# A change to a kernel

A Trainium2 kernel in raw Bass. Each change is traced through the code before it is run; then its result is given, and at the end why.

## The inputs

From the reference program:

~~~python
D_MODEL = 1024
BATCH = 1
SEQ = 512
DEPTH = 1
DEC_BATCH = 8
DEC_SEQ = 1
PAST_LEN = 4096
PAGE_SIZE = 128
HG_HEADS = 8
HG_FDIM = 64
HG_IDIM = 64
HG_W = HG_HEADS * HG_FDIM
HG_IW = HG_HEADS * HG_IDIM
RET_HEADS = 4
RET_DK = 128
RET_DV = 128
RET_QW = RET_HEADS * RET_DK
RET_VW = RET_HEADS * RET_DV
D_FF = 2816
CONV_W = 3
PLE_DIM = 256
CHUNK = 64
ROPE_BASE = 10000.0
EPS = 1e-6
IN_SPLITS = (HG_W, HG_W, HG_IW, HG_IW, RET_QW, RET_QW, RET_VW, RET_VW, D_MODEL, D_MODEL)
IN_COLS = 2 * HG_W + 2 * HG_IW + 2 * RET_QW + 2 * RET_VW + 2 * D_MODEL
kernel_name = 'hybrid_hgrn2_retention_convffn_step'
_drawn_inputs = setup_inputs
def setup_inputs(seed: int = 0) -> dict:
    key = jax.random.key(seed)
    ks = jax.random.split(key, 24)
    def nrm(k, shape, scale):
        return jax.random.normal(k, shape, jnp.float32) * scale
    def gain(k, shape):
        return 1.0 + 0.05 * jax.random.normal(k, shape, jnp.float32)
    return {
        'x_prompt': nrm(ks[0], (BATCH, SEQ, D_MODEL), 1.0),
        'x_sample': nrm(ks[1], (DEC_BATCH, DEC_SEQ, D_MODEL), 1.0),
        'state_hgrn': nrm(ks[2], (DEPTH, DEC_BATCH, HG_HEADS, HG_FDIM, HG_IDIM), 0.5),
        'state_ret': nrm(ks[3], (DEPTH, DEC_BATCH, RET_HEADS, RET_DK, RET_DV), 1.0),
        'state_conv': nrm(ks[4], (DEPTH, DEC_BATCH, CONV_W - 1, D_FF), 1.0),
        'p_prompt': nrm(ks[5], (DEPTH, BATCH, SEQ, PLE_DIM), 1.0),
        'p_sample': nrm(ks[6], (DEPTH, DEC_BATCH, DEC_SEQ, PLE_DIM), 1.0),
        'lb_logits': nrm(ks[7], (DEPTH + 1, HG_W), 0.5),
        'w_in': nrm(ks[8], (DEPTH, D_MODEL, IN_COLS), D_MODEL ** -0.5),
        'g_mix': gain(ks[9], (DEPTH, D_MODEL)),
        'g_hg_out': gain(ks[10], (DEPTH, HG_IW)),
        'g_ret_out': gain(ks[11], (DEPTH, RET_VW)),
        'w_br_hg': nrm(ks[12], (DEPTH, HG_IW, D_MODEL), HG_IW ** -0.5),
        'w_br_ret': nrm(ks[13], (DEPTH, RET_VW, D_MODEL), RET_VW ** -0.5),
        'w_out': nrm(ks[14], (DEPTH, D_MODEL, D_MODEL), D_MODEL ** -0.5),
        'g_ffn': gain(ks[15], (DEPTH, D_MODEL)),
        'w_up': nrm(ks[16], (DEPTH, D_MODEL, 2 * D_FF), D_MODEL ** -0.5),
        'conv_w': nrm(ks[17], (DEPTH, CONV_W, D_FF), CONV_W ** -0.5),
        'conv_b': nrm(ks[18], (DEPTH, D_FF), 0.01),
        'w_down': nrm(ks[19], (DEPTH, D_FF, D_MODEL), D_FF ** -0.5),
        'g_ple': gain(ks[20], (DEPTH, D_MODEL)),
        'w_ple': nrm(ks[21], (DEPTH, PLE_DIM, D_MODEL), PLE_DIM ** -0.5),
        'w_ple_gate': nrm(ks[22], (DEPTH, D_MODEL, D_MODEL), D_MODEL ** -0.5),
        'g_final': gain(ks[23], (D_MODEL,)),
    }
def setup_inputs(seed=0):
    import zlib
    import numpy as np
    out = dict(_drawn_inputs(seed))
    spreads = {}
    factors = {'g_hg_out': 3.11, 'g_ret_out': 3.579, 'conv_b': 8.0, 'g_ple': 26.488}
    for name, (base, spread) in spreads.items():
        noise = np.random.default_rng([zlib.crc32(name.encode()), seed]).standard_normal(out[name].shape)
        drawn = base * np.exp(spread * noise) if base else spread * noise
        out[name] = __import__('jax').numpy.asarray(drawn.astype(out[name].dtype))
    for name, factor in factors.items():
        out[name] = (out[name] * factor).astype(out[name].dtype)
    return out
~~~

## The kernel

This version passes the check below. Parts that the changes do not touch are left out, as marked.

~~~python
import concourse.bass as bass
from concourse import mybir
from contextlib import ExitStack
NT = 512
NS = 8
TT = NT + NS
HT = TT // 2
DM = 1024
DC = DM // 128
CH = 128
NCH = NT // CH
LV = 7
FF = 2816
FC = FF // 128
PD = 256
EPS = 1e-6
WMAX = FC // 2 * 128
# ... lines 18 to 20 left out
SIZE = dict(A=1024, V=1024, B=1024, C=1024, D=1024, E=1024, F=1024, G=WMAX, H=1280)
M_B, M_C, M_F, M_G = 3, 19, 35, 36
L_C, L_F, L_S, L_H, L_Y = 8, 16, 18, 24, 26
MERGES = LV + 1
class Steps:
    def __init__(self, eng, sem, after=None):
        self.eng, self.sem, self.base, self.k, self.it, self.per = eng, sem, 0, 0, 0, 0
        self.after = after
    def loop(self, it, per):
        self.base, self.k, self.it, self.per = self.base + self.k, 0, it, per
    def end(self, rounds):
        assert self.k == self.per, (self.k, self.per)
        self.base, self.k, self.it, self.per = self.base + rounds * self.per, 0, 0, 0
# ... lines 34 to 39 left out
def hybrid_layer(nc, x_prompt, x_sample, state_hgrn, state_ret, state_conv, p_prompt, p_sample,
# ... lines 41 to 44 left out
    fp, fr, u32 = mybir.dt.float32, mybir.dt.float32r, mybir.dt.uint32
    ALU, ACT = mybir.AluOpType, mybir.ActivationFunctionType
    MUL, ADD, SUB = ALU.mult, ALU.add, ALU.subtract
# ... lines 48 to 54 left out
    xt_dram = nc.dram_tensor("x_transposed", [128, DC, TT], fp).ap()
    vs_dram = nc.dram_tensor("sample_values", [2, NS, 512], fp).ap()
    base = (nc.sbuf_base + 31) // 32 * 32
    def at(name, shape, off, dt=fp):
        size = 4
        for n in shape[1:]:
            size *= n
        assert off + size <= 212832, (name, off + size)
        return nc.alloc_sbuf_tensor_at(name, shape, dt, offset=base + off)
    class Region:
        def __init__(self, start, stop):
            self.at, self.stop = start, stop
        def __call__(self, name, shape, dt=fp):
# ... lines 68 to 70 left out
            t = at(name, shape, self.at, dt)
            self.at += (size + 31) // 32 * 32
            assert self.at <= self.stop, (name, self.at, self.stop)
            return t
    r = Region(0, 33792)
    raw = [r(f"raw{i}", [128, WMAX]) for i in range(2)]
    whi = [r(f"whi{i}", [128, WMAX], fr) for i in range(2)]
    wlo = [r(f"wlo{i}", [128, WMAX], fr) for i in range(2)]
    r = Region(33792, 49152)
    NCST = consts.shape[1]
    CST0 = r.at
    cst = r("cst", [128, NCST])
    msk = r("msk", [128, LV * 64], u32)
    ones128 = r("ones128", [128, 128])
    ones1024 = r("ones1024", [128, 128])
# ... lines 86 to 88 left out
    ssx = r("ssx", [128, 8])
    ot = r("ot", [128, 512])
    ident = cst[:, offs["ident"]:offs["ident"] + 128]
    blk64 = cst[:, offs["blk64"]:offs["blk64"] + 128]
    headsel = cst[:, offs["headsel"]:offs["headsel"] + 2]
    cosT = cst[:, offs["cos"]:offs["cos"] + TT]
    sinT = cst[:, offs["sin"]:offs["sin"] + TT]
    decay = cst[:, offs["decay"]:offs["decay"] + 512]
    qdec = cst[:, offs["qdec"]:offs["qdec"] + 512]
    kdec = cst[:, offs["kdec"]:offs["kdec"] + 4]
    g128 = cst[:, offs["g128"]:offs["g128"] + 4]
    gam = cst[:, offs["gam"]:offs["gam"] + 4]
    r = Region(49152, 49152 + 33280)
    xah = r("xah", [128, DC, TT], fr)
    xal = r("xal", [128, DC, TT], fr)
    XA_END = 82432
    r = Region(XA_END, 212832)
    G0 = r.at
# ... lines 107 to 109 left out
    G1 = r.at
# ... lines 111 to 117 left out
    AG0 = r.at
    ghg = r("ghg", [128, 4, TT])
    AR0 = r.at
    kr = r("kr", [128, 4, TT])
    vr = r("vr", [128, NCH, 512])
    v8r = r("v8r", [NS, 512])
    grt = r("grt", [128, 4, TT])
    vst = r("vst", [128, 512])
    tl = [None] + [r(f"tl{i}", [128, 4, CH >> i]) for i in range(1, LV + 1)]
    sbd = r("sbd", [128, 4, 128])
    qz = r("qz", [128, 2, NS])
    sq = r("sq", [128, 512])
    rs = r("rs", [128, 512])
    vb = r("vb", [128, 1024])
    ks8 = r("ks8", [128, 8])
    qs8 = r("qs8", [128, 8])
    sqs = r("sqs", [128, 16])
    rss = r("rss", [128, 16])
    smp = r("smp", [128, 2, NS])
    one = r("one", [128, 1])
    T0 = r.at
# ... lines 139 to 141 left out
    r = Region(T0, r.at)
# ... lines 143 to 147 left out
    ktk = at("ktk", [128, 512], r.at)
    sgf = r("sgf", [128, TT])
    rst = r("rst", [128, 4, 128])
    ss = at("ss", [128, 8, 64], r.at)
    zq = [at(f"zq{i}", [128, 4, 2, CH // 2], o)
          for i, o in enumerate((T0 + 10400, r.at + 2048, r.at - 2048, T0 + 3 * TT * 4))]
    rsm = r("rsm", [128, 8, 128])
    r = Region(G0, 212832)
    xtok = at("xtok", [128, 5, DM], G1)
    xnr = r("xnr", [128, 5, DM])
    dg = r("dg", [NS, NS])
    vrow = r("vrow", [128, 2, 128])
    xstg = at("xstg", [128, DC, TT], AR0)
    xsm = at("xsm", [128, DC, NS], AR0 + 16640 + 2048)
    gab = at("gab", [128, 2 * DC, TT], G1)
    assert G1 + 16 * TT * 4 <= AG0
    ahh = at("ahh", [128, 4, TT], G0 + 4 * TT * 4, fr)
    ahl = at("ahl", [128, 4, TT], G0, fr)
    arh = at("arh", [128, 4, TT], G0 + 8 * TT * 4, fr)
    arl = at("arl", [128, 4, TT], AG0, fr)
    A0, B0, H0 = 49152, 49152 + 91520, 49152 + 91520 + 33280
    r = Region(A0, B0)
    ach = r("ach", [128, FC, TT], fr)
    acl = r("acl", [128, FC, TT], fr)
    r = Region(B0, H0)
    xbh = r("xbh", [128, DC, TT], fr)
    xbl = r("xbl", [128, DC, TT], fr)
# ... lines 175 to 181 left out
    F0 = r.at
# ... lines 183 to 186 left out
    cs = at("cs", [128, FC, 10], H0 + 16640)
    stT = at("stT", [128, FC, 16], A0 + 40000)
    strow = at("strow", [16, FF], A0 + 48000)
    csr = at("csr", [10, FF], F0)
    r = Region((CST0 + 4 * offs["cos"] + 31) // 32 * 32, CST0 + 4 * NCST + 4 * LV * 64)
    pxh = r("pxh", [128, 2, TT], fr)
    pxl = r("pxl", [128, 2, TT], fr)
    r = Region(A0, B0)
    ptok = at("ptok", [128, 5, PD], F0)
# ... lines 196 to 202 left out
    with ctx:
        def sem(name):
            return ctx.enter_context(nc.semaphore(name))
        acc = [ctx.enter_context(nc.psum_tensor(f"acc{i}", [128, 2, 512], fp)) for i in range(2)]
        lvb = ctx.enter_context(nc.psum_tensor("lvb", [128, 2, 512], fp))
        ob = ctx.enter_context(nc.psum_tensor("ob", [128, 512], fp))
        mb = ctx.enter_context(nc.psum_tensor("mb", [128, 512], fp))
# ... lines 210 to 219 left out
        misc_full = sem("misc_full")
# ... lines 221 to 225 left out
        set_up = sem("set_up")
# ... lines 227 to 244 left out
        v_full = sem("v_full")
        v_taken = sem("v_taken")
        smp_staged = sem("smp_staged")
        staged = sem("staged")
        outer_ready = sem("outer_ready")
        vst_ready = sem("vst_ready")
        sq_ready = sem("sq_ready")
        o_free = sem("o_free")
        a_done = sem("a_done")
        ss_loaded = sem("ss_loaded")
        vs_stored = sem("vs_stored")
        vb_loaded = sem("vb_loaded")
# ... lines 257 to 298 left out
        def parts(sec, k, it, per=4):
            return it * per + (SEC[sec][1] + k)
        def tidx(sec, k, it, per=4):
# ... lines 302 to 308 left out
        def state(h2):
            return sbd[64 * h2:64 * h2 + 64, :, 64 * h2:64 * h2 + 64]
# ... lines 311 to 388 left out
        def _(pe):
            def taken():
                pe.sem_inc(pe_passed, 1)
# ... lines 392 to 424 left out
            mm.then_inc(misc_full, 1)
# ... lines 426 to 437 left out
            pe.matmul(mb[:, 0:NS], ones1024[0:NS, :], dg[0:NS, 0:NS], start=True, stop=True).then_inc(misc_full, 1)
            def vectors():
# ... lines 440 to 442 left out
                pe.transpose(mb[:, 48:136], vrow[0:88, 1, :], ident[0:88, 0:88]).then_inc(misc_full, 1)
# ... lines 444 to 481 left out
            def scores(use, it):
                levels = [l for l in (2 * use, 2 * use + 1) if l < LV]
                pe.wait_ge(zq_ready, it * LV + (levels[-1] + 1))
# ... lines 485 to 506 left out
            with pe.Fori(0, 4) as it:
# ... lines 508 to 518 left out
                mm.then_inc(misc_full, 1)
# ... lines 520 to 526 left out
                for h in range(8):
                    mm = pe.matmul(ob[64 * (h % 2):64 * (h % 2) + 64, (h // 2) * 128:(h // 2 + 1) * 128],
                                   vst[:, h * 64:(h + 1) * 64], sfull[:, h, :], start=False, stop=h >= 6)
                mm.then_inc(o_ready, 1)
                for h in range(8):
                    mm = pe.matmul(mb[64 * (h % 2):64 * (h % 2) + 64, (h // 2) * 64:(h // 2 + 1) * 64],
                                   khat[:, h * 64:(h + 1) * 64], vst[:, h * 64:(h + 1) * 64],
                                   start=True, stop=True)
                mm.then_inc(misc_full, 1)
                def head_squares():
                    pe.wait_ge(sq_ready, it + 1)
                    wait_misc(M_B, 2, it, 4)
                    pe.matmul(mb[:], blk64, sq[:], start=True, stop=True).then_inc(misc_full, 1)
# ... lines 540 to 546 left out
                for b in range(NS):
                    for h2 in range(2):
                        mm = pe.matmul(mb[64 * h2:64 * h2 + 64, b:b + 1], ss[:, b, :], qz[:, h2, b:b + 1],
                                       start=True, stop=True)
                mm.then_inc(misc_full, 1)
            pe.wait_ge(v_taken, 17)
            with pe.Fori(0, 4) as it:
# ... lines 554 to 570 left out
                for h in range(4):
                    out = ob[:, h * 128:(h + 1) * 128]
# ... lines 573 to 576 left out
                for h in range(4):
                    mm = pe.matmul(mb[:, h * 128:(h + 1) * 128], ktk[:, h * 128:(h + 1) * 128],
                                   vst[:, h * 128:(h + 1) * 128], start=True, stop=True)
                mm.then_inc(misc_full, 1)
                product("C", 2, it, 0, 2, range(4), 0, xah, xal, last=False)
                pe.wait_ge(sq_ready, it + 5)
                wait_misc(M_C, 1, it, 4)
                pe.matmul(mb[:], ones128[:], sq[:], start=True, stop=True).then_inc(misc_full, 1)
                product("C", 2, it, 0, 2, range(4, 8), 4, xah, xal, first=False, wait_unit=False)
                wait_misc(M_C, 2, it, 4)
                pe.wait_ge(smp_staged, it + 5)
                pe.wait_ge(rsm_ready, it + 1)
                for b in range(NS):
                    for r in range(2):
                        rows = slice(64 * r, 64 * r + 64)
                        mm = pe.matmul(mb[rows, b:b + 1], rsm[:, b, rows], qs8[:, b:b + 1], start=True, stop=True)
                mm.then_inc(misc_full, 1)
# ... lines 594 to 596 left out
                pe.matmul(mb[:, 0:8], blk64, sqs[:, 0:8], start=True, stop=True)
                pe.matmul(mb[:, 8:16], ones128[:], sqs[:, 8:16], start=True, stop=True).then_inc(misc_full, 1)
# ... lines 599 to 605 left out
            for j in range(2):
                pe.transpose(ob[:, j * NS:(j + 1) * NS], ptok[0:NS, 4, j * 128:(j + 1) * 128], ident[0:NS, 0:NS])
# ... lines 608 to 623 left out
            for j in range(FC):
                mm = pe.transpose(mb[:, j * 16:(j + 1) * 16], strow[:, j * 128:(j + 1) * 128],
                                  ident[0:16, 0:16])
            mm.then_inc(misc_full, 1)
# ... lines 628 to 690 left out
            token_sums(tg, True).then_inc(misc_full, 1)
            y_tile(7, 7)
        @block.scalar
        def _(act):
# ... lines 695 to 697 left out
            def taken():
                act.sem_inc(act_passed, 1)
            def hi(sec, k, it, size=None):
                act.wait_ge(raw_loaded[k % 2], it * 64 + 32 * ((SEC[sec][0] + k) // 2 + 1))
                n = size or SIZE[sec]
                act.activation(whi[k % 2][:, 0:n], raw[k % 2][:, 0:n], ACT.Copy).then_inc(hi_ready, 1)
# ... lines 704 to 712 left out
            act.dma_start(cst[:, 0:offs["cos"]], consts[:, 0:offs["cos"]]).then_inc(ident_loaded, 16)
            act.wait_ge(set_up, 4)
            act.activation(ssx[:, 5:6], eps[:], ACT.Sqrt)
            for q, i in enumerate((4, 0, 1, 2, 3)):
                n = 128 if i < 4 else NS
                act.wait_ge(x_loaded[i], 16)
                act.activation(xnr[0:n, i, :], xtok[0:n, i, :], ACT.Square,
                               accum_out=ssx[0:n, i:i + 1]).then_inc(x_sq, 1)
# ... lines 721 to 723 left out
            act.dma_start(cst[:, offs["cos"]:], consts[:, offs["cos"]:]).then_inc(const_loaded, 16)
# ... lines 725 to 727 left out
            act.activation(xah[:, :, NT:TT], xsm[:], ACT.Copy).then_inc(xa_hi, 1)
            for j in range(DC):
                act.wait_ge(x_tile, j + 1)
                act.activation(xah[:, j, 0:NT], x_bank(j), ACT.Copy,
# ... lines 732 to 747 left out
            def branch_hi(t, it, n):
                act.wait_ge(a_done, it + (n + 1))
                taken()
                act.activation(chunk(t, it), m4(ot[:]), ACT.Copy).then_inc(ah_hi, 1)
            def pad_queries(l, it):
                act.wait_ge(prep, it * 8 + (l + 1))
                if l >= 4:
                    act.wait_ge(sc_full, it * LV + (l - 3))
                taken()
                hb = 1 << l
                for p in range(2):
                    rows = slice(64 * p, 64 * p + 64)
                    src = lq[l % 4][rows].rearrange("k c (b two h) -> k c b two h", two=2, h=hb)[:, :, :, 1, :]
                    dst = zq[l % 4][rows, :, p, :].rearrange("k c (b h) -> k c b h", h=hb)
                    ins = act.activation(dst, src, ACT.Copy)
                ins.then_inc(zq_ready, 1)
            for it in range(2):
                for k in range(4):
                    done("V", k, it)
                    ahead("V", k, it)
                    if k % 2 == 0:
                        act.wait_ge(v_full, it * 4 + (k + 1))
                        act.activation(two(hiT[:]), ps2(0), ACT.Copy).then_inc(acc_free[0], 1)
                    else:
                        act.activation(two(sg[1][:]), ps2(1), ACT.Sigmoid).then_inc(sig_ready, 1)
                        act.wait_ge(v_full, it * 4 + (k + 1))
                        taken()
                        cols = slice(it * 256 + 128 * (k // 2), it * 256 + 128 * (k // 2) + 128)
                        act.activation(vhg[:, :, cols], m4(lvb[:, 0, :]), ACT.Copy).then_inc(v_taken, 1)
                        act.wait_ge(v_full, it * 4 + (k + 2))
# ... lines 778 to 784 stand in the diff
            act.dma_start(vs_dram[0], v8h[:]).then_inc(vs_stored, 16)
            def hgrn_chunk(it, last=False):
                act.wait_ge(misc_full, it * 4 + (M_B - 2))
                taken()
                act.activation(vst[:], vhg[:, it, :], ACT.Copy).then_inc(vst_ready, 1)
                act.wait_ge(ss_stored, it * 16 + 16)
                act.wait_ge(misc_full, it * 4 + M_B)
                taken()
                act.dma_start(ss[:], state_hgrn[0].rearrange("b (c two) k v -> (two k) c b v", two=2)[:, it])\
                    .then_inc(ss_loaded, 16)
                for k, scale in ((0, 1.0), (1, KSCALE)):
                    done("B", k, it)
                    ahead("B", k, it)
                    act.wait_ge(rot_done, it * 2 + (k + 1))
                    for a, b in ((0, 64), (64, 0)):
                        act.activation(two(xs[k][a:a + 64, :]), ps2(k, b, b + 64), ACT.Copy,
                                       scale=scale).then_inc(swapped, 1)
                    if k == 0:
                        act.wait_ge(vs_stored, 16)
                        for h2 in range(2):
                            v = vs_dram[0, :, bass.ds(it * 128 + 64 * h2, 64)]
                            act.dma_start(vb[64 * h2:64 * h2 + 64, 0:512].rearrange("k (b v) -> k b v", b=NS),
                                          v.unsqueeze(0).broadcast_to([64, NS, 64])).then_inc(vb_loaded, 16)
                        for l in range(4, LV):
                            pad_queries(l, it)
                    else:
                        act.wait_ge(misc_full, it * 4 + (M_B + 1))
                        act.activation(khat[:], mb[:], ACT.Copy).then_inc(misc_free, 1)
                done("B", 2, it)
                ahead("B", 2, it, "C" if last else None)
                act.wait_ge(v_full, it * 2 + 9)
                act.activation(two(hiT[:]), ps2(2), ACT.Copy).then_inc(acc_free[0], 1)
# ... lines 817 to 821 left out
                act.activation(sq[:], ob[:], ACT.Square).then_inc(sq_ready, 1)
                act.wait_ge(misc_full, it * 4 + (M_B + 3))
                act.activation(rs[:], mb[:], ACT.Sqrt, bias=eps[:]).then_inc(misc_free, 1)
                act.wait_ge(v_full, it * 2 + 10)
                taken()
                act.activation(vr[:, :, bass.ds(it * 128, 128)], m4(lvb[:, 0, :]), ACT.Copy).then_inc(v_taken, 1)
                act.wait_ge(v_full, it * 2 + 11)
                taken()
                act.activation(v8r[:, bass.ds(it * 128, 128)], lvb[0:NS, 1, 0:128], ACT.Copy).then_inc(v_taken, 1)
                if not last:
                    for l in range(4):
                        pad_queries(l, it + 1)
# ... lines 834 to 843 left out
            with act.Fori(0, 4) as it:
                act.wait_ge(misc_full, it * 4 + (M_C - 3))
                taken()
                act.activation(kst[:], chunk(kr, it), ACT.Copy)
                act.activation(vst[:], vr[:, it, :], ACT.Copy).then_inc(vst_ready, 1)
                act.wait_ge(rsm_stored, it * 16 + 16)
                act.wait_ge(misc_full, it * 4 + M_C)
                taken()
                act.dma_start(rsm[:], state_ret[0].rearrange("b h d v -> h d b v")[it]).then_inc(rsm_loaded, 16)
                for k in range(4):
                    if k == 3:
                        branch_hi(arh, it, 4)
                        act.wait_ge(misc_full, it * 4 + (M_C + 4))
                        act.activation(rss[:], mb[:, 0:16], ACT.Sqrt, bias=eps[:]).then_inc(misc_free, 1)
                        act.wait_ge(smp_done, it + 1)
                        taken()
                        for i, t in enumerate((ahh, arh)):
                            act.activation(t[:, it, NT:TT], smp[:, i], ACT.Copy).then_inc(smp_hi, 1)
# ... lines 862 to 865 left out
                    if k == 0:
                        act.wait_ge(vs_stored, 32)
                        act.dma_start(vb[:].rearrange("k (b v) -> k b v", b=NS),
                                      vs_dram[1, :, bass.ds(it * 128, 128)].unsqueeze(0)
                                      .broadcast_to([128, NS, 128])).then_inc(vb_loaded, 32)
                    if k == 1:
                        act.wait_ge(ret_o, it + 1)
                        act.activation(sq[:], ob[:], ACT.Square).then_inc(sq_ready, 1)
                        act.wait_ge(misc_full, it * 4 + (M_C + 2))
                        act.activation(rs[:], mb[:], ACT.Sqrt, bias=eps[:]).then_inc(misc_free, 1)
                        act.wait_ge(rsm_ready, it + 1)
                        taken()
                        act.dma_start(ret_sample[0].rearrange("b h d v -> h d b v")[it], rsm[:])\
                            .then_inc(rsm_stored, 16)
            for h2 in range(2):
                act.dma_start(hg_prompt[0, 0].rearrange("(c two) k v -> two k c v", two=2)[h2],
                              state(h2)).then_inc(stored, 16)
# ... lines 883 to 888 left out
            with act.Fori(0, 2) as it:
                for k in range(4):
# ... lines 891 to 894 left out
                    act.activation(xah[:, it * 4 + k, :], m1[:], ACT.Copy).then_inc(mix_hi, 1)
            for j in range(2):
                act.wait_ge(p_full, j + 1)
                act.activation(pxh[:, j, 0:NT], lvb[:, j, :], ACT.Copy).then_inc(p_hi, 1)
            act.activation(pxh[:, :, NT:TT], ob[:, 0:2 * NS].rearrange("p (a b) -> p a b", a=2),
                           ACT.Copy).then_inc(p_hi, 1)
            act.dma_start(strow[:], state_conv[0].rearrange("b w n -> (b w) n")).then_inc(st_loaded, 16)
            def residual(sec, tile, it, per, gain):
# ... lines 903 to 905 left out
                act.activation(xbh[:, j, :], hT[:, j, :], ACT.Copy,
# ... lines 907 to 917 left out
            act.wait_ge(misc_full, M_F + 1)
            act.activation(stT[:].rearrange("p a b -> p (a b)"), mb[:, 0:FC * 16], ACT.Copy).then_inc(misc_free, 1)
            inverse_rms(0)
            def ffn(it, nxt=None):
                for k in range(4):
# ... lines 923 to 933 left out
                    else:
                        act.wait_ge(act_ready, it * 2 + (k // 2 + 2))
                        taken()
                        act.activation(ach[:, it * 2 + k // 2, :], gg[:], ACT.Copy).then_inc(ac_hi, 1)
# ... lines 938 to 940 left out
            def down(it, nxt=None):
                for k in range(4):
# ... lines 943 to 946 left out
                    if nxt and k < 3:
                        w = min(512, FF - 2 * k * 512)
                        act.wait_ge(lv_full, L_S + 2 * k + 1)
                        act.activation(csr[:, 2 * k * 512:2 * k * 512 + w], lvb[0:10, 0, 0:w],
                                       ACT.Copy).then_inc(lv_free[0], 1)
# ... lines 952 to 959 left out
            for j in range(DC):
# ... lines 961 to 970 left out
                act.activation(yT[:, j, :], hT[:, j, :], ACT.Copy, scale=vc[:, 32 + j:33 + j]).then_inc(y_ready, 1)
                if j % 2:
                    y_copy(j - 1, j - 1)
            act.wait_ge(misc_full, M_G + 1)
            act.activation(rt[:, 0:4], mb[:, 0:4], ACT.Sqrt, bias=eps[:])
            act.activation(rt[0:NS, 4:5], mb[0:NS, 4:5], ACT.Sqrt, bias=eps[0:NS]).then_inc(misc_free, 1)
# ... lines 977 to 984 left out
        def _(dve):
            def taken():
                dve.sem_inc(dve_passed, 1)
# ... lines 988 to 991 left out
            def lo(sec, k, it):
                dve.wait_ge(hi_ready, unit(sec, k, it) + 1)
                n = SIZE[sec]
                dve.tensor_tensor(wlo[k % 2][:, 0:n], raw[k % 2][:, 0:n], whi[k % 2][:, 0:n].bitcast(fp),
                                  SUB).then_inc(lo_ready, 1)
# ... lines 997 to 1005 left out
            dve.wait_ge(misc_full, 1)
            dve.tensor_copy(xstg[:, :, NT:TT], mb[:, 0:64].rearrange("p (a b) -> p a b", b=NS)).then_inc(misc_free, 1)
# ... lines 1008 to 1011 left out
            def token_scale(i, q):
                n = 128 if i < 4 else NS
                dve.wait_ge(x_root, q + 1)
                dve.reciprocal(ssx[0:n, i:i + 1], ssx[0:n, i:i + 1]).then_inc(x_scale, 1)
                dve.wait_ge(x_scale, q + 1)
                if i < 4:
                    dve.tensor_scalar(xnr[:, i, :], xtok[:, i, :], ssx[:, i:i + 1], None, MUL).then_inc(x_norm, 1)
            token_scale(4, 0)
            dve.tensor_scalar(dg[0:NS, 0:NS], ident[0:NS, 0:NS], ssx[0:NS, 4:5], float(DM), MUL, MUL).then_inc(x_diag, 1)
# ... lines 1021 to 1028 left out
            dve.wait_ge(misc_full, 2)
            dve.tensor_tensor(xsm[:], mb[:, 0:NS].unsqueeze(1).broadcast_to([128, DC, NS]), xstg[:, :, NT:TT],
                              MUL).then_inc(misc_free, 1)
            dve.wait_ge(misc_full, 3)
            dve.tensor_copy(vc[:], mb[:, 0:136]).then_inc(misc_free, 1)
            dve.wait_ge(misc_free, 3)
            dve.tensor_tensor(xsm[:], xsm[:], vc[:, 8:16].unsqueeze(2).broadcast_to([128, DC, NS]),
# ... lines 1036 to 1038 left out
            dve.tensor_tensor(xal[:, :, NT:TT], xsm[:], xah[:, :, NT:TT].bitcast(fp), SUB).then_inc(xa_lo, 1)
            for j in range(DC):
                dve.wait_ge(xa_hi, j + 2)
                dve.scalar_tensor_tensor(xal[:, j, 0:NT], x_bank(j), vc[:, 8 + j:9 + j],
                                         xah[:, j, 0:NT].bitcast(fp), MUL, SUB).then_inc(xa_lo, 1)
            step(dve.tensor_tensor(lbt[:, 0, :], vc[:, 0:4], vc[:, 4:8], ALU.max))
            step(dve.tensor_tensor(lbt[:, 1, :], vc[:, 0:4], lbt[:, 0, :], SUB))
            dve.tensor_tensor(lbt[:, 2, :], vc[:, 4:8], lbt[:, 0, :], SUB).then_inc(vec_ready, 1)
            lo("A", 1, 0)
            dve.wait_ge(lb_exp, 1)
            step(dve.tensor_tensor(lbt[:, 5, :], lbt[:, 1, :], lbt[:, 2, :], ADD))
            step(dve.reciprocal(lbt[:, 5, :], lbt[:, 5, :]))
            step(dve.tensor_tensor(lbt[:, 3, :], lbt[:, 1, :], lbt[:, 5, :], MUL))
            step(dve.tensor_scalar(lbt[:, 4, :], lbt[:, 3, :], -1.0, 1.0, MUL, ADD))
            for it in range(2):
                for k in range(4):
# ... lines 1055 to 1062 left out
                    else:
                        dve.wait_ge(acc_free[1], tidx("A", k, it) + 1)
                        dve.tensor_scalar(fT[:, j, :], sgf[:], lbt[:, 4, bass.ds(it * 2 + k // 2, 1)],
                                          lbt[:, 3, bass.ds(it * 2 + k // 2, 1)], MUL, ADD).then_inc(f_done, 1)
            with dve.Fori(0, 2) as it:
                for k in range(4):
                    done("V", k, it)
                    ahead("V", k, it)
                    if k % 2:
                        dve.wait_ge(sig_ready, it * 2 + (k // 2 + 5))
                        dve.scalar_tensor_tensor(two(ghg[:, it * 2 + k // 2, :]), ps2(1),
                                                 vc[:, bass.ds(it * 2 + (40 + k // 2), 1)],
# ... lines 1075 to 1081 stand in the diff
                    dve.wait_ge(merged, it * MERGES + (n + 1))
                    taken()
                    if n == LV:
                        dve.copy_predicated(
                            sfull[:], ident.bitcast(u32).unsqueeze(1).broadcast_to([128, 8, CH]),
                            lvb[:, 1, 0:8].unsqueeze(2).broadcast_to([128, 8, CH])).then_inc(merged, 1)
# ... lines 1088 to 1090 left out
                    on = msk[:, n * 64:(n + 1) * 64].rearrange("s (b h) -> s b h", h=hb).unsqueeze(1)\
                        .broadcast_to([128, 8, 64 // hb, hb])
                    src = lvb[:, n % 2, :].rearrange("s (e b h) -> s e b h", e=8, h=hb)
                    dve.copy_predicated(dst[:, :, :, 1, :], on, src).then_inc(merged, 1)
            def rotate(dst, k, it):
                step(dve.tensor_tensor(xs[k][:], xs[k][:], sinT, MUL))
                dve.wait_ge(acc_free[k], tidx("B", k, it) + 1)
                dve.tensor_tensor(dst, dst, xs[k][:], ADD).then_inc(rot_done, 1)
            def chunk(t, c):
                return t[:, :, bass.ds(c * CH, CH)]
            def gate_outputs(gate, it, n, per=1):
                step(dve.reciprocal(rs[:], rs[:]))
                dve.wait_ge(ah_lo, it * per + (n + 1))
                dve.tensor_tensor(ot[:], ob[:], rs[:], MUL).then_inc(o_free, 1)
                dve.wait_ge(o_free, it + (n + 2))
                dve.tensor_tensor(m4(ot[:]), m4(ot[:]), chunk(gate, it), MUL).then_inc(a_done, 1)
            def branch_lo(t_lo, t_hi, it, n):
                dve.wait_ge(ah_hi, it + (n + 1))
                dve.tensor_tensor(chunk(t_lo, it), m4(ot[:]), chunk(t_hi, it).bitcast(fp), SUB).then_inc(ah_lo, 1)
# ... lines 1110 to 1113 left out
            def hgrn_chunk(it, before=None):
# ... lines 1115 to 1132 left out
                step(dve.tensor_tensor(ss[:], ss[:], fT[:, it, NT:TT].unsqueeze(2).broadcast_to([128, NS, 64]), MUL))
                dve.wait_ge(outer_ready, it + 1)
                dve.tensor_tensor(ss[:], ss[:], vb[:, 0:512].rearrange("p (b v) -> p b v", b=NS),
                                  ADD).then_inc(ss_ready, 1)
                done("B", 2, it)
                ahead("B", 2, it)
                dve.wait_ge(o_ready, it + 1)
                dve.wait_ge(prep, it * 8 + 8)
                for h2 in range(2):
                    mine = slice(64 * h2, 64 * h2 + 64)
                    step(dve.tensor_tensor(state(h2), state(h2), tl[LV][mine].broadcast_to([64, 4, 64]), MUL))
                dve.wait_ge(misc_full, it * 4 + (M_B + 2))
                for h2 in range(2):
                    mine = slice(64 * h2, 64 * h2 + 64)
                    grown = dve.tensor_tensor(state(h2), state(h2),
                                              mb[mine, 0:256].rearrange("p (c v) -> p c v", c=4), ADD)
                grown.then_inc(misc_free, 1)
                dve.wait_ge(misc_free, it * 4 + (M_B + 3))
                gate_outputs(ghg, it, 0)
                done("B", 3, it)
                ahead("B", 3, it)
                dve.wait_ge(misc_full, it * 4 + (M_B + 4))
                taken()
                dve.tensor_copy(qT[:, it, NT:TT], mb[:, 0:NS]).then_inc(misc_free, 1)
                branch_lo(ahl, ahh, it, 0)
            step.loop(0, 6)
            hgrn_chunk(0)
            step.end(1)
            with dve.Fori(0, 3) as it:
                step.loop(it, 6)
                hgrn_chunk(it + 1, before=it)
            step.end(3)
            last_gate(3)
            dve.wait_ge(misc_free, M_C)
            with dve.Fori(0, 4) as it:
                step.loop(it, 4)
# ... lines 1169 to 1173 left out
                dve.tensor_tensor(m4(ktk[:]), m4(lvb[:, 1, :]), kdec.unsqueeze(2).broadcast_to([128, 4, 128]),
                                  MUL).then_inc(lv_free[1], 1)
                ahead("C", 0, it)
                done("C", 1, it)
                ahead("C", 1, it)
                dve.wait_ge(ret_o, it + 1)
                step(dve.tensor_tensor(rst[:], rst[:], g128.unsqueeze(2).broadcast_to([128, 4, 128]), MUL))
                dve.wait_ge(misc_full, it * 4 + (M_C + 1))
                dve.tensor_tensor(rst[:], rst[:], m4(mb[:]), ADD).then_inc(misc_free, 1)
                dve.wait_ge(rsm_loaded, it * 16 + 16)
                dve.wait_ge(outer_ready, it + 5)
                grown = rsm[:].rearrange("p b v -> p (b v)")
                dve.scalar_tensor_tensor(grown, grown, gam[:, bass.ds(it, 1)], vb[:], MUL, ADD).then_inc(rsm_ready, 1)
                dve.wait_ge(misc_free, it * 4 + (M_C + 2))
                gate_outputs(grt, it, 4, per=3)
                dve.wait_ge(misc_full, it * 4 + (M_C + 3))
                taken()
                dve.tensor_copy(qr[:, it, NT:TT], mb[:, 0:NS]).then_inc(misc_free, 1)
# ... lines 1192 to 1206 left out
                for i, (t_lo, t_hi) in enumerate(((ahl, ahh), (arl, arh))):
                    dve.wait_ge(smp_hi, it * 2 + (i + 1))
                    taken()
                    dve.tensor_tensor(t_lo[:, it, NT:TT], smp[:, i], t_hi[:, it, NT:TT].bitcast(fp),
                                      SUB).then_inc(ah_lo, 1)
# ... lines 1212 to 1214 left out
            with dve.Fori(0, 2) as it:
                for k in range(4):
# ... lines 1217 to 1224 left out
                    dve.tensor_tensor(m1[:], m1[:], m2[:], ADD).then_inc(mix_sum, 1)
                    ahead("D", k, it)
                    dve.wait_ge(mix_hi, it * 4 + (k + 1))
                    dve.tensor_tensor(xal[:, it * 4 + k, :], m1[:], xah[:, it * 4 + k, :].bitcast(fp),
                                      SUB).then_inc(mix_lo, 1)
            def residual(sec, tile, it, per, gain, n):
                j = it * per + tile
                dve.tensor_tensor(two(hT[:, j, :]), ps2(tile), two(hT[:, j, :]), ADD).then_inc(acc_free[tile % 2], 1)
                def low():
                    dve.wait_ge(xb_hi, it * per + (n + tile + 1))
                    dve.scalar_tensor_tensor(xbl[:, j, :], hT[:, j, :], vc[:, bass.ds(j + gain, 1)],
                                             xbh[:, j, :].bitcast(fp), MUL, SUB).then_inc(xb_lo, 1)
                return low
            for j in range(2):
                dve.wait_ge(p_hi, j + 1)
                dve.tensor_tensor(pxl[:, j, 0:NT], lvb[:, j, :], pxh[:, j, 0:NT].bitcast(fp), SUB).then_inc(p_lo, 1)
            dve.wait_ge(p_hi, 3)
            dve.tensor_tensor(pxl[:, :, NT:TT], ob[:, 0:2 * NS].rearrange("p (a b) -> p a b", a=2),
                              pxh[:, :, NT:TT].bitcast(fp), SUB).then_inc(p_lo, 1)
# ... lines 1244 to 1255 left out
            old = stT[:].rearrange("p j (b w) -> p j b w", w=2)
# ... lines 1257 to 1266 left out
            def ffn(it, nxt=None):
                for k in range(4):
                    done("F", k, it)
                    j = it * 2 + k // 2
                    if k % 2 == 0:
# ... lines 1272 to 1279 left out
                        dve.scalar_tensor_tensor(cv[:, 0:NT], a[:, 2:NT + 2], w2, cv[:, 0:NT], MUL,
                                                 ADD).then_inc(c_ready, 1)
                    else:
# ... lines 1283 to 1286 left out
                        dve.tensor_tensor(acl[:, j, :], gg[:], ach[:, j, :].bitcast(fp), SUB).then_inc(ac_lo, 1)
# ... lines 1288 to 1312 left out
            for j in range(DC):
# ... lines 1314 to 1322 left out
                dve.tensor_tensor(hT[:, j, :], hT[:, j, :], tp[:], ADD).then_inc(h_new, 1)
# ... lines 1324 to 1327 left out
                if j == 4:
                    dve.tensor_copy(ytok[0:NS, 4, 0:512], ob[0:NS, :]).then_inc(ys_taken, 1)
# ... lines 1330 to 1337 left out
            for i in range(5):
# ... lines 1339 to 1341 left out
                else:
                    last, from_sbuf = ob[0:NS, :], 512
# ... lines 1344 to 1347 left out
        def _(pool):
            def taken():
                pool.sem_inc(pool_passed, 1)
# ... lines 1351 to 1353 left out
            for t, v in ((ones128, 1.0 / 128), (ones1024, 1.0 / DM), (eps, EPS), (ssx, 1.0), (sbd, 0.0), (one, 1.0)):
                pool.memset(t[:], v).then_inc(set_up, 1)
# ... lines 1356 to 1358 left out
            def first_level(c):
                step(pool.tensor_tensor(lk[0][:], one[:].unsqueeze(2).broadcast_to([128, 4, CH]), chunk(fT, c), SUB))
                pool.tensor_tensor(lq[0][:], chunk(qT, c), chunk(fT, c), MUL)
                pool.tensor_tensor(qk[:], chunk(qT, c), lk[0][:], MUL).then_inc(prep, 1)
            def next_level(l, c=None):
# ... lines 1364 to 1367 left out
                t0 = (chunk(fT, c) if l == 1 else tl[l - 1][:]).rearrange("p c (b two) -> p c b two", two=2)
# ... lines 1369 to 1371 left out
                def decays(i):
                    if hb == 1:
                        return t0[:, :, :, i]
                    return t0.rearrange("p c b two -> p (c b) two")[:, :, i:i + 1]\
                        .broadcast_to([128, 4 * (CH // (2 * hb)), hb])
# ... lines 1377 to 1380 left out
                pool.tensor_tensor(tl[l][:], t0[:, :, :, 0], t0[:, :, :, 1], MUL).then_inc(prep, 1)
            def outer(k, w, n):
                pool.wait_ge(vb_loaded, n)
                v = vb[:, 0:NS * w].rearrange("k (b v) -> k b v", b=NS)
                pool.tensor_tensor(v, v, k.unsqueeze(2).broadcast_to([128, NS, w]), MUL).then_inc(outer_ready, 1)
# ... lines 1386 to 1391 stand in the diff
            first_level(0)
            for l in range(1, 4):
                pool.wait_ge(prep, l)
                next_level(l, 0)
            def hgrn(it, last=False):
                for l in range(4, LV + 1):
                    pool.wait_ge(prep, it * 8 + l)
                    pool.wait_ge(sc_full, it * LV + (l - 3))
# ... lines 1400 to 1403 left out
                pool.tensor_tensor(qz[:], qT[:, it, NT:TT].unsqueeze(1).broadcast_to([128, 2, NS]),
                                   headsel.unsqueeze(2).broadcast_to([128, 2, NS]), MUL).then_inc(smp_staged, 1)
                step(pool.tensor_tensor(ks8[:], one[:].broadcast_to([128, NS]), fT[:, it, NT:TT], SUB))
                outer(ks8[:], 64, it * 32 + 32)
                if not last:
                    pool.wait_ge(sc_full, it * LV + LV)
# ... lines 1410 to 1417 left out
            with pool.Fori(0, 3) as it:
                step.loop(it, 2)
# ... lines 1420 to 1424 left out
            pool.wait_ge(sc_full, 4 * LV)
# ... lines 1426 to 1435 left out
            def squares(j, n):
# ... lines 1437 to 1439 left out
                pool.tensor_tensor(ssq[:], ssq[:], sqt[:], ADD).then_inc(ssq_ready, 1)
            pool.wait_ge(acc_free[0], tidx("E", 0, 0) + 1)
            step(pool.memset(ssq[:], 0.0))
            with pool.Fori(0, 2) as it:
                step.loop(it, 4)
# ... lines 1445 to 1474 left out
def shape_tables():
# ... lines 1476 to 1495 left out
    offs, at = {}, 0
# ... lines 1497 to 1529 left out
~~~

## The check

Each version is built for the chip and then run in the instruction-level simulator with its race detector on. The run must end, and the outputs must be finite and agree with the reference within bounds. A version can fail by a data race, a semaphore race, a deadlock, NaN or inf, wrong values, a read of memory that it has not written, or a refusal by the build. The simulator fills memory that was never written with NaN and refuses most reads of bytes that still belong to an earlier tile. The race detector takes semaphore waits and drains, with what follows from them, as order. Queue order serves between TensorE's matmuls and transposes, except in the row-tile case below; on another engine it does not order a compute instruction's write after an earlier compute instruction's read, whatever the distance. It also counts as data races, when nothing orders them, two engines on one PSUM bank and 32-partition quadrant, reads included; two matmuls from different row tiles of one tiling mode into one bank and quadrant; and two Pool instructions in which different Q7 cores both read or both write the same 16 partitions, the cores being counted from each operand's start partition. A wait on an engine's compute instruction covers its earlier compute instructions. Most reads of SBUF or PSUM bytes last written under another tensor's name are refused, padding included.

## Change 1, to the kernel above

~~~diff
--- before.py
+++ after.py
@@ -778,7 +778,7 @@
                         taken()
                         act.activation(v8h[:, cols], lvb[0:NS, 1, 0:128], ACT.Copy).then_inc(v_taken, 1)
                     if it == 1 and k < 2:
-                        act.wait_ge(set_up, 7)
+                        act.wait_ge(set_up, 8)
                         for l in (2 * k, 2 * k + 1):
                             pad_queries(l, 0)
             act.wait_ge(v_taken, 9)
@@ -1075,7 +1075,7 @@
                                                  two(sg[1][:]), MUL, MUL).then_inc(acc_free[1], 1)
             dve.wait_ge(const_loaded, 32)
             dve.wait_ge(xt_stored, 16)
-            dve.wait_ge(set_up, 7)
+            dve.wait_ge(set_up, 8)
             def merge(use, it):
                 for n in (2 * use, 2 * use + 1):
                     dve.wait_ge(sc_full, it * LV + min(n + 1, LV))
@@ -1386,6 +1386,8 @@
             pool.wait_ge(acc_free[0], 5)
             pool.wait_ge(f_done, 5)
             pool.wait_ge(set_up, 6)
+            pool.tensor_tensor(sq[:, 0:8], ssx[:, 0:8], cst[:, 0:8], ALU.pow).then_inc(set_up, 0+1)
+            pool.wait_ge(set_up, 8)
             for z in zq:
                 pool.memset(z[:], 0.0)
             pool.memset(sfull[:], 0.0).then_inc(set_up, 1)
~~~

### Trace

1. The diff, in order.
   - Hunk 1 (ACT, in the second "V" round): the wait before `pad_queries(l, 0)` goes from `set_up` 7 to 8.
   - Hunk 2 (DVE, before `merge` is defined): the wait goes from `set_up` 7 to 8.
   - Hunk 3 (Pool, after `pool.wait_ge(set_up, 6)`): a new `tensor_tensor` with `ALU.pow` reads `ssx[:, 0:8]` and `cst[:, 0:8]`, writes `sq[:, 0:8]` and increments `set_up` by `0+1`. After it comes a new `pool.wait_ge(set_up, 8)`, ahead of the `zq` and `sfull` memsets.

2. Increments of `set_up` before the new code. The loop `for t, v in ((ones128, ...), (ones1024, ...), (eps, EPS), (ssx, 1.0), (sbd, 0.0), (one, 1.0))` holds six pairs, each with `.then_inc(set_up, 1)`. The count goes 1, 2, 3, 4, 5, 6. ACT's `act.wait_ge(set_up, 4)` comes before its use of `eps` and `ssx`, the third and fourth items, which agrees with a start at 0.

3. Could the three unprinted lines after the loop (1356 to 1358) add another increment? The earlier code waits for 6 here, and `pool.memset(sfull[:], 0.0).then_inc(set_up, 1)` makes 7. ACT's wait for 7 guards its writes into `zq`, and DVE's wait for 7 guards its writes into `sfull`. Had the count already been 7 before that memset, both waits could have opened before the clears and would have ordered nothing. The old waits for 7 therefore make six earlier increments and a seventh from `sfull` likely.

4. Operands of the new instruction. `sq` and `ssx` are SBUF tensors allocated by `r(...)`, and `cst` is also SBUF. All are fp32, each slice is [128, 8], and all start at partition 0. The Trainium skill on GPSIMD excludes PSUM operands, and none appears here. On support for `pow` in a Pool two-tensor instruction the skill does not say, and no printed line refuses it. The slices lie inside widths of 512 for `sq` and 8 for `ssx`.

5. Are the bytes read by it written and ordered? `ssx` is cleared by Pool as the fourth set-up item, and `pool.wait_ge(set_up, 6)` covers that. ACT then writes column 5 and the `accum_out` columns, and DVE's `reciprocal` follows `x_root`. Pool's `f_done` wait of 5 lies after the printed DVE `token_scale(4, 0)` and the normalisation stage, so DVE's earlier work is covered. The `cst` head arrives by DMA under `ident_loaded`; DVE used `ident` in `dg` before `f_done`. The exact wait is unprinted, but the passing code needs the load complete there too. Values are roots' reciprocals or 1.0 in the initial cells, with nothing visibly negative.

6. Does the write to `sq` collide with a user? The first printed write of it by ACT is `act.activation(sq[:], ob[:], ACT.Square)` in `hgrn_chunk`. ACT first meets `act.wait_ge(set_up, 8)` in the V rounds, beyond the pow's increment. No earlier printed `sq` access exists, so this write causes no race of its own.

7. Pool by hand with the new lines. After the set-up loop `set_up` is 6, and `pool.wait_ge(set_up, 6)` opens. The pow completes and adds `0+1`, which is 1, giving 7. The next line is `pool.wait_ge(set_up, 8)`. Who supplies the eighth increment? The remaining printed one is `.then_inc(set_up, 1)` on the `sfull` memset, two statements below on the same Pool stream. It cannot issue until the wait opens. The wait needs 8 and the value stays at 7.

8. Could another engine raise it? Every printed `set_up` line on ACT and DVE is a wait. By step 3 a hidden increment that completes before this point is unlikely: in the old code such an extra would have let the guards of 7 open early.

9. What the stop takes with it. ACT reaches `act.wait_ge(set_up, 8)` at `it == 1`, `k == 0`, and stays there. DVE cannot pass its own wait of 8. Pool never runs `first_level(0)`, so `prep` stays at 0 and `zq_ready`, on which PE's `scores` depends, never rises. Without the Pool self-wait the consumer counts would have fitted, since 6 + 1 + 1 = 8; only the added wait stands ahead of its own supplier.

10. Weighing. The Pool self-wait is unsatisfiable on every schedule. A refusal of `pow` on Pool at build is possible but nothing printed supports it. The data accesses of the new instruction show no race. The forecast is a hang at `pool.wait_ge(set_up, 8)` with `set_up` at 7.

Verdict before the run: it deadlocks (chance of passing: 2 in 100).

### Result

The version deadlocked.

~~~text
DeadlockException: Deadlock detected!
simulate(): machine quiescent with 12 timeline(s) still parked — deadlock:
  Core 0: PL waits for an instruction of its own.
  The program has branches, so an instruction said to be still to come may never run.
  Core 0: PL is stuck at I-6906 (Memset, kernel.py:1392): set_up (Sem123) is 7 and must be >= 8. PL I-6910 (Memset, kernel.py:1393) would add 1, but comes 4 instructions after this wait, on the same engine.
  Core 0: PE is stuck at I-1481 (RegisterAlu, just before kernel.py:413): hi_ready (Sem102) is 15 and must be >= 16. ACT I-4555 (Activation, kernel.py:703) would add 1, but comes 7 instructions after I-4546, where ACT is stuck; 44 more instructions would add to it.
  Core 0: ACT is stuck at I-4546 (EventSemaphore, just before kernel.py:762): set_up (Sem123) is 7 and must be >= 8. PL I-6910 (Memset, ker
~~~

## Trying a fix

Step 7 found it: PL holds I-6906 with `set_up` at 7 against 8, and its own I-6910, the `sfull` memset, is the supplier behind it. The Pool wait must count only the pow, hence 7; the printed ACT and DVE waits of 8 fit. The message is cut in ACT's entry.

~~~diff
--- before.py
+++ after.py
@@ -1388,5 +1388,5 @@
             pool.wait_ge(set_up, 6)
             pool.tensor_tensor(sq[:, 0:8], ssx[:, 0:8], cst[:, 0:8], ALU.pow).then_inc(set_up, 0+1)
-            pool.wait_ge(set_up, 8)
+            pool.wait_ge(set_up, 7)
             for z in zq:
                 pool.memset(z[:], 0.0)
~~~

The six set-up memsets and the pow give 7, so the Pool wait opens; the `sfull` memset then gives 8, which releases ACT and DVE after both the clears and the write to `sq`. The increment of `sfull` is ordered after the wait of 7, so it cannot race with it. Left over is the risk of an unprinted wait for 7, or of an unordered read of `ssx` or `cst`; both look unlikely. Chance of passing: 90 in 100.

The patched version passed the check.

The run confirms that 7 for the Pool wait, with the ACT and DVE waits left at 8, ends the deadlock; the patched version was not run on a chip. This is a cure: the `pow`, its increment and the Pool wait of the change all stay, and nothing is given up. The pass also bears out the try's guess about left-out lines, that none holds a wait or an access that fails the check.

## Why change 1 failed

The rule that decides comes from the code: an engine's own stream cannot pass a wait whose last increment stands behind it on that stream. Before the change, Pool's wait on `set_up` here counted no more than the six set-up memsets, all earlier on its stream. A chip would be harmed too: the hang page of the Trainium skill lists an unsatisfiable set of semaphore waits as a cause of hangs.

The trace in hindsight. The forecast was right, and step 7 decided it. Step 5 holds two false statements that do not touch the outcome. It says "`ssx` is cleared by Pool", but the pair is `(ssx, 1.0)`. It says "Values are roots' reciprocals or 1.0", but column 5 is the root of `eps`, `sqrt(1e-6)` = 0.001, with no printed reciprocal.

Step 4's doubt about `pow` on Pool is settled for the build and the simulator: the patched version, which keeps the instruction, passed. Step 3 inferred the left-out lines 1356 to 1358 from the old waits, and the reported 7 confirms it. Step 5's view of the `ident_loaded` wait rested on left-out lines; the patched version, which still reads `cst[:, 0:8]` there, passed with the race detector on.

To carry over. When a change adds a wait, changes a semaphore target or adds an increment, recount the total at each waiting place, and check that no wait on an engine needs an increment that stands later in that same engine's stream.
